# A change to a kernel

A Trainium2 kernel in raw Bass. Each change is traced through the code before it is run; then its result is given, and at the end why.

## The inputs

From the reference program:

~~~python
D_MODEL = 1024
BATCH = 1
SEQ = 512
DEPTH = 2
N_MEM = 256
XA_HEADS = 4
XA_HD = D_MODEL // XA_HEADS
W_A = D_MODEL
H_A = 8
HD_A = W_A // H_A
CONV_A = 4
C_RG = 8.0
W_B = D_MODEL // 2
POOL_WINDOWS = (2, 4, 8, 16)
G_B = len(POOL_WINDOWS)
HD_B = W_B // G_B
IN_AB = 2 * W_A + W_B
OUT_AB = W_A + W_B
CONV_C = 31
D_FF = 3 * D_MODEL
CONV_F = 3
EPS = 1e-6
N_EVEN = (DEPTH + 1) // 2
N_ODD = DEPTH // 2
DEPTH_2 = 1
GRID_W = 64
HEAD_DIM = 64
RWKV_HEADS = 8
RWKV_WIDTH = RWKV_HEADS * HEAD_DIM
DECAY_RANK = 64
ICLR_RANK = 64
GATE_RANK = 128
NA_HEADS = 8
NA_WIDTH = NA_HEADS * HEAD_DIM
NA_MAX_WIN_ROWS = 8
NA_WIN_COLS = 16
N_GROUPS = 4
EXPERTS_PER_GROUP = 8
N_EXPERTS = N_GROUPS * EXPERTS_PER_GROUP
D_EXPERT = 256
TOP_K_IN_GROUP = 2
RMS_EPS = 1e-6
GN_EPS = 64e-5
NEG_INF = -1e30
RWKV_COLS = 3 * RWKV_WIDTH + 2 * DECAY_RANK + 2 * ICLR_RANK + GATE_RANK
NA_COLS = 3 * NA_WIDTH
GATE_COLS = 2 * D_MODEL
IN_COLS = RWKV_COLS + NA_COLS + GATE_COLS
def setup_inputs(seed=0):
    out = dict(first_inputs(seed))
    for name, value in second_inputs(seed + 1).items():
        if name != "x":
            out[name + "_2"] = value
    return out
def setup_inputs(seed=0):
    import zlib
    import numpy as np
    out = dict(_drawn_inputs(seed))
    spreads = {}
    factors = {'a_gate_x_b': 4.694,
     'a_gate_a_b': 8.0,
     'c_b_pw1': 3.386,
     'c_ln_b': 3.149,
     'xa_norm': 4.07,
     'xa_mem_norm': 2.908,
     'lnx_g_2': 2.937,
     'lnx_b_2': 6.447,
     'q_gain_2': 8.0,
     'k_gain_2': 8.0,
     'rpb_2': 7.654,
     'b_gate_2': 8.0,
     'b_router_group_2': 46.943,
     'b_router_expert_2': 3.135}
    for name, (base, spread) in spreads.items():
        noise = np.random.default_rng([zlib.crc32(name.encode()), seed]).standard_normal(out[name].shape)
        drawn = base * np.exp(spread * noise) if base else spread * noise
        out[name] = __import__('jax').numpy.asarray(drawn.astype(out[name].dtype))
    for name, factor in factors.items():
        out[name] = (out[name] * factor).astype(out[name].dtype)
    return out
~~~

## The kernel

This version passes the check below. Parts that the changes do not touch are left out, as marked.

~~~python
from contextlib import ExitStack
import numpy as np
import concourse.bass as bass
from concourse import mybir
F32 = mybir.dt.float32
F32R = mybir.dt.float32r
U8 = mybir.dt.uint8
U32 = mybir.dt.uint32
ALU = mybir.AluOpType
ACT = mybir.ActivationFunctionType
AX_X = mybir.AxisListType.X
P = 128
D = 1024
S = 512
# ... lines 15 to 26 left out
HEAD = 64
# ... lines 28 to 32 left out
CHUNK = 64
# ... lines 34 to 36 left out
LEVELS = 6
# ... lines 38 to 57 left out
    at, n = {}, 0
    for key, _, _ in _vector_names():
        at[key] = n
# ... lines 61 to 63 left out
        at[key] = n
        n += taps * width // P
    for key in ("q_gain", "k_gain"):
        at[key] = n
        n += 1
    return at, n
def _plan():
    plan = [("ab_in", h) for h in range(8)] + [("pool_in", i) for i in range(2)]
    plan += [("ab_out_a", i) for i in range(4)] + [("ab_out_b", i) for i in range(2)]
    for l in range(DEPTH):
# ... lines 74 to 77 left out
        for p in range(3):
            plan += [(f"up{l}", 8 * p + i) for i in range(8)] + [(f"down{l}", 4 * p + i) for i in range(4)]
# ... lines 80 to 85 left out
def _consts():
    p = np.arange(P)
    c = {"ident": np.eye(P), "head_ones": (p[:, None] // HEAD == p[None, :] // HEAD)}
    t = np.arange(16)
    for g, w in enumerate(POOL_WINDOWS):
        c[f"pool{g}"] = np.broadcast_to(1.0 / np.minimum(t + 1, w), (P, 16))
    col = np.arange(GRID_W)
# ... lines 93 to 96 left out
    c["gn_eps"] = np.full((P, 1), GN_EPS)
    c["kk_eps"] = np.full((P, 1), 1e-12)
    c["ones"] = np.ones((P, P))
    c["seg8"] = np.broadcast_to((np.arange(32) % 8 != 0), (P, 32))
    c["seg4"] = np.broadcast_to((np.arange(16) % 4 != 0), (P, 16))
# ... lines 102 to 112 stand in the diff
    p = np.arange(P)
    c = {"before": p[:, None] < p[None, :], "one32": np.ones((P, 32)),
         "block": np.broadcast_to(np.arange(SPARE), (P, SPARE)),
         "expert": np.broadcast_to(np.arange(N_EXPERTS), (P, N_EXPERTS)),
         "above": np.broadcast_to(N_EXPERTS - 1.0 - np.arange(N_EXPERTS), (P, N_EXPERTS)),
         "row": p[:, None] + P * np.arange(3)[None, :],
# ... lines 119 to 130 stand in the diff
    for k, v in arrays.items():
        at[k] = (n, v.shape[1])
        n += v.shape[1]
    return at, n
class Line:
    counting = True
    def __init__(self, sem, step=1):
        self.sem, self.step, self.count, self.value = sem, step, 0, {}
    def mark(self, *event):
        self.count += self.step
        assert self.value.get(event, self.count) == self.count, event
        self.value[event] = self.count
        return self.sem, self.step
    def at(self, *event):
        return self.sem, (self.value.get(event, self.step) if Line.counting else self.value[event])
    def now(self):
        return self.sem, self.count
class Counting:
    def matmul(self, *args, **kw):
        return self
    transpose = activation = tensor_tensor = scalar_tensor_tensor = tensor_scalar = tensor_copy = matmul
    tensor_reduce = tensor_tensor_scan = copy_predicated = reciprocal = memset = matmul
    dma_start = indirect_dma_start = matmul
    def then_inc(self, *args):
        return self
    def wait_ge(self, *args):
        return self
def build(nc, stream, vectors, consts, rconsts, x_in, mem_in, gates_w, group_w, lora_w,
# ... lines 159 to 161 left out
    def line(name, step=1):
        lines.append(Line(stack.enter_context(nc.semaphore(name)), step))
# ... lines 164 to 166 left out
    def sb(ctx, name, shape, dt=F32):
        return ctx.enter_context(nc.sbuf_tensor(name, shape, dt))
# ... lines 169 to 177 left out
    bank = [stack.enter_context(nc.psum_tensor(f"bank{i}", [P, S], F32)) for i in range(8)]
    def const(name):
        a, n = c_at[name]
        return cst[:, a:a + n]
# ... lines 182 to 238 left out
        p_shift = sb(ph, "p_shift", [P, 2, S])
        p_mu0 = sb(ph, "p_mu0", [P, 15])
        p_rcol = sb(ph, "p_rstd_col", [P, 4])
        p_gain8 = sb(ph, "p_gain8", [P, 1])
    first_half.close()
# ... lines 244 to 250 stand in the diff
        rw_kk = sb(ph, "rw_kk", [P, S])
        rw_ksum = sb(ph, "rw_ksum", [P, 2, S])
        rw_tokV = sb(ph, "rw_tok_V", [P, 4, P])
        rw_tail = sb(ph, "rw_tail", [P, 2, S])
        rw = []
# ... lines 256 to 263 stand in the diff
        na_v = sb(ph, "na_v", [P, 4, RW])
        na_qk = sb(ph, "na_qk", [P, 2, S])
        na_bias = sb(ph, "na_bias", [P, 14, GRID_W])
        na_score = sb(ph, "na_score", [P, 4, S])
        na_pT = sb(ph, "na_pT", [P, 4, S])
# ... lines 269 to 318 left out
    pool_rw = [line(f"pool_rwkv{d}") for d in range(2)]
# ... lines 320 to 341 left out
    def take_bank(T, name, freed_by, *event):
        b = bank_turn[0] % 7
        assert bank_of.get(name, b) == b, name
        bank_turn[0] += 1
        if bank_freed[b]:
            T.wait_ge(*bank_freed[b][0].at(*bank_freed[b][1]))
        bank_freed[b] = (freed_by, event)
        bank_of[name] = b
        return bank[b]
    def held(*name):
        return bank[bank_of[name]]
# ... lines 353 to 364 left out
    def act_take(A, n):
        for m in new_splits(n):
# ... lines 367 to 369 left out
            A.activation(ring(m)["hi"][m % SLOTS][:, :], ring(m)["raw"][m % RAW][:, :],
                         ACT.Copy).then_inc(*w_hi.mark(m))
# ... lines 372 to 376 left out
    def matmul(T, out_ap, lhsT, rhs, first=True, last=True):
        return T.matmul(out_ap, lhsT, rhs, start=first, stop=last, skip_group_check=True)
# ... lines 379 to 382 left out
    def project(T, n, cols, c, acts, tiles, b, done, event, ready=None, width=S):
# ... lines 384 to 393 left out
        return V.scalar_tensor_tensor(out=out_ap, in0=in0, scalar=scalar, in1=in1, op0=op0, op1=op1)
    def ts(V, out_ap, a, s1, s2, op0, op1=None):
# ... lines 396 to 401 left out
    def act_norm_tile(A, i, j, x_ready, xg_free=None, square_free=None):
# ... lines 403 to 419 left out
    def pe_norm_sum(T, i, j, bank7_free=None):
# ... lines 421 to 423 left out
        matmul(T, bank[7][:, :], const("ones"), square[:, j % 2, :], j == 0, j == KT - 1).then_inc(
            *pe_norm.mark(i, "sum", j))
    def act_norm_root(A, i):
        A.wait_ge(*pe_norm.at(i, "sum", KT - 1))
        A.activation(root[:, :], bank[7][:, :], ACT.Sqrt, scale=1.0 / D, bias=const("eps")).then_inc(
# ... lines 429 to 434 left out
    def pe_out(T, units, cols, acts, tiles, done, tag, i=None, ready=None):
# ... lines 436 to 452 left out
    def dve_out(V, units, cols, done, added, tag, i=None, bias=None):
# ... lines 454 to 498 left out
        for half, (mine, ahead) in enumerate(ab_heads_of):
# ... lines 500 to 516 left out
        for half, (mine, ahead) in enumerate(ab_heads_of):
# ... lines 518 to 541 left out
    def act_mixer(A):
        A.wait_ge(*dve_ab.at("s"))
        A.activation(decay_e, decay_s, ACT.Exp, scale=-1.0).then_inc(*act_ab.mark("decay_exp"))
        for half, (mine, ahead) in enumerate(ab_heads_of):
# ... lines 546 to 581 left out
            for h4, h in enumerate(mine):
                A.wait_ge(*dve_ab.at("ya", h))
                A.activation(ab_y_hi[:, h, :], ab_gate[:, h4, :], ACT.Copy).then_inc(*act_ab.mark("y_hi", h))
        for n in units_of("ab_out_a", 4):
            act_take(A, n)
        for g in range(4):
            A.wait_ge(*pe_ab.at("xa", KT - 1))
            A.wait_ge(*dve_ab.at("grouped", g))
            A.activation(ab_y_hi[:, g, :], ab_ga[:, g, :], ACT.Copy).then_inc(*act_ab.mark("yb_hi", g))
# ... lines 591 to 623 left out
        for half, (mine, ahead) in enumerate(ab_heads_of):
# ... lines 625 to 716 left out
    def pe_xa_stage(T, l):
# ... lines 718 to 733 left out
        for u in range(4):
# ... lines 735 to 737 left out
            for t in range(2):
                b = take_bank(T, (l, "v", u, t), dve_xa, l, "v", u, t)
                rows = slice(t * P, (t + 1) * P)
# ... lines 741 to 904 left out
    def act_ffn(A, l):
        m, i = ffn[l], f_norm_before(l)
        A.wait_ge(*normed(i))
        for p in range(3):
            for j in range(KT):
# ... lines 910 to 920 left out
                A.activation(m["hi"][p % 2][:, j, :], m["u"][:, s, :], ACT.Copy).then_inc(*act_f.mark(l, "hi", ch))
# ... lines 922 to 961 left out
    def pe_conformer(T):
# ... lines 963 to 984 left out
        for j in range(KT):
            T.wait_ge(*act_c.at("square", j))
            matmul(T, b[:, :], const("ones"), square[:, j % 2, :], j == 0, j == KT - 1).then_inc(*pe_c.mark("var", j))
        pe_out(T, units_of("pw2", 4), 2 * P, (c_s_hi, c_s_lo), range(KT), pe_c, ("x",), 4,
               ready=lambda k: dve_c.at("s_lo", k))
    def act_conformer(A):
        A.wait_ge(*normed(3))
        n_diag = 0
        for j in range(KT):
# ... lines 994 to 1001 left out
            for k in c_order:
                if n_diag >= 4:
                    A.wait_ge(*pe_c.at("conv", n_diag - 4))
                A.activation(c_diag[:, n_diag % 4, :], const("ident"), ACT.Copy, scale=c_tap(j)(k)).then_inc(
# ... lines 1006 to 1008 left out
        A.activation(c_mu[:, :], held("c_mean")[:, :], ACT.Copy, scale=1.0 / D).then_inc(*act_c.mark("mean"))
# ... lines 1010 to 1015 left out
        A.activation(c_mu[:, :], held("c_var")[:, :], ACT.Sqrt, scale=1.0 / D, bias=const("eps")).then_inc(
            *act_c.mark("root"))
        for j in range(KT):
# ... lines 1019 to 1021 left out
            A.activation(c_s_hi[:, j, :], c_h[:, j, :], ACT.Copy).then_inc(*act_c.mark("s_hi", j))
# ... lines 1023 to 1114 left out
    def pe_second(T):
# ... lines 1116 to 1124 left out
        for u in range(2):
# ... lines 1126 to 1128 left out
            for t in range(4):
                rows = slice(t * P, (t + 1) * P)
# ... lines 1131 to 1136 left out
        for t in range(4):
            for c in range(2):
# ... lines 1139 to 1142 left out
                matmul(T, b[:, :], const("head_ones"), square[:, c, :]).then_inc(*pe_p.mark("qk_sum", t, c))
# ... lines 1144 to 1149 left out
    def act_second(A):
        A.wait_ge(*x_spilled.at("x"))
        for s, (name, u, c, mu) in enumerate(p_shifts):
# ... lines 1153 to 1157 left out
            A.activation(shift_target(s), p_shift[:, s % 2, :], ACT.Copy, scale=p_mu0[:, mu:mu + 1]).then_inc(
# ... lines 1159 to 1165 left out
        for t in range(4):
            act_take(A, place[("na_qk", t)])
            for c in range(2):
# ... lines 1169 to 1173 left out
                A.activation(root[:, :], held("qk_sum", t, c)[:, :], ACT.Sqrt, scale=1.0 / HEAD,
                             bias=const("eps")).then_inc(*act_p.mark("qk_root", t, c))
# ... lines 1176 to 1182 left out
    def dve_second(V):
# ... lines 1184 to 1188 left out
        ts(V, p_gain8[:, :], vcol("q_gain"), HEAD ** -0.5, None, ALU.mult).then_inc(*dve_p.mark("gain8"))
# ... lines 1190 to 1246 left out
                advance(dirs)
                advance(others)
            others.append(tail(t))
        while others:
            advance(others)
# ... lines 1252 to 1266 stand in the diff
    up_low = [(1, 0), (0, 1)]
    chunk_order = [list(range(8)), list(range(8))[::-1]]
    def rkv_of(t):
        return [rw_rkv[:, t % 2, m, :] for m in range(3)]
    def wait_second(E):
# ... lines 1272 to 1278 left out
    def sp_mixers(Y):
        wait_second(Y)
        Y.dma_start(rw_c[:, :], rconsts).then_inc(*rw_const_load.mark("constants"))
        Y.dma_start(rw_masks_f32, level_masks.rearrange("p m c -> p (m c)")).then_inc(*rw_const_load.mark("masks"))
        Y.dma_start(rw_up[:, :, :], lora_w).then_inc(*rw_const_load.mark("up"))
# ... lines 1284 to 1287 left out
        def tail(t):
            for step in range(TAIL_STEPS):
                if step == 4 and t + 2 < 4:
# ... lines 1291 to 1295 left out
        def attention():
            Y.dma_start(na_v[:, :, :], p_spill[36:40].rearrange("t p c -> p t c")).then_inc(*na_v_load.mark("v"))
            for t in range(4):
# ... lines 1299 to 1302 left out
                for par in range(2):
# ... lines 1304 to 1306 left out
                    for a in range(2):
                        Y.dma_start(na_bias[a * HEAD:(a + 1) * HEAD, :, :],
                                    bias_na[h, 1 - a:15 - a, :, :].rearrange("m q k -> q m k")).then_inc(
                            *na_bias_load[a].mark(h))
                    for step in range(6):
# ... lines 1312 to 1315 left out
    def pe_mixers(T):
        wait_second(T)
        T.wait_ge(*rw_const_load.at("up"))
        def quarter(t):
            T.wait_ge(*act_kk.at("square", t))
            b = take_bank(T, ("kk", t), act_kk, "root", t)
            matmul(T, b[:, :], const("head_ones"), rw_temps[0][0]).then_inc(*pe_kk.mark("sum", t))
            b = take_bank(T, ("tokV", t), act_kk, "tokV", t)
            T.wait_ge(*rkv_load[t % 2][2].at(t))
            for i in range(4):
                mm = T.transpose(b[:, i * P:(i + 1) * P], rkv_of(t)[2][:, i * P:(i + 1) * P], const("ident"))
            mm.then_inc(*pe_kk.mark("tokV", t))
            return [direction(t, d) for d in range(2)]
        def direction(t, d):
            done, by_act, by_dve = pe_rw[d], act_rw[d], dve_rw[d]
            one = rw[d]
            R, A_, B, K, Bh, Kh = [one[m][:, :] for m in ("R", "A", "B", "K", "Bh", "Kh")]
            rows, cols = slice(d * HEAD, (d + 1) * HEAD), slice(t * P, (t + 1) * P)
            b = take_bank(T, ("lw", t, d), by_act, "lw", t)
            matmul(T, b[:, :], rw_up[rows, 0, cols], wl[rows, :]).then_inc(*done.mark("lw", t))
            b = take_bank(T, ("a", t, d), by_act, "a", t)
            matmul(T, b[:, :], rw_up[rows, 1, cols], al[rows, :]).then_inc(*done.mark("a", t))
            yield
            yield
            b = take_bank(T, ("At", t, d), by_act, "At", t, 1)
            T.wait_ge(*by_dve.at("A", t))
            for i in range(4):
# ... lines 1343 to 1355 stand in the diff
            yield
            products("KA", K, A_, by_dve, "lak")
# ... lines 1358 to 1379 stand in the diff
                if l == 2:
                    products("KR", K, R, by_dve, "Lrk")
                if l == 3 or l == 4:
                    name, src = (("tokB", Bh), ("tokK", Kh))[l - 3]
                    b = take_bank(T, (name, t, d), by_act, name, t)
                    T.wait_ge(*pool_rw[d].at(name, t))
# ... lines 1386 to 1409 stand in the diff
            b_eo = [take_bank(T, ("MN", t, d, e), by_dve, "N", t, e) for e in range(2)]
            UW, tokB, tokK = one["UW"], one["tokB"], one["tokK"]
            for par in range(2):
                hc = slice(par * HEAD, (par + 1) * HEAD)
                for c in range(8):
                    i, rows, b = c // 2, slice((c % 2) * HEAD, (c % 2 + 1) * HEAD), b_eo[c % 2]
                    o, o2 = slice(i * HEAD, (i + 1) * HEAD), slice((4 + i) * HEAD, (5 + i) * HEAD)
                    matmul(T, b[hc, o], UW[rows, par, i, HEAD:P], tokB[rows, i, hc])
# ... lines 1418 to 1441 stand in the diff
                b = take_bank(T, ("S", t, d, step), by_dve, "S", t, step)
                c = order[step]
                T.wait_ge(*by_dve.at("S", t, step - 1))
                for par in range(2):
# ... lines 1446 to 1456 stand in the diff
        def tail(t):
            yield
            b = take_bank(T, ("tail_sum", t), dve_tail, "centred", t)
            T.wait_ge(*act_tail.at("y", t))
            matmul(T, b[:, :], const("head_ones"), rw_tail[:, 0, :]).then_inc(*pe_tail.mark("sum", t))
# ... lines 1462 to 1464 left out
            matmul(T, b[:, :], const("head_ones"), rw_tail[:, 1, :]).then_inc(*pe_tail.mark("var", t))
# ... lines 1466 to 1469 left out
            matmul(T, b[:, :], const("head_ones"), rw_ksum[:, t % 2, :]).then_inc(*pe_tail.mark("bonus", t))
# ... lines 1471 to 1473 left out
        def attention():
            for h in range(8):
                t, hc = h // 2, slice((h % 2) * HEAD, (h % 2 + 1) * HEAD)
                yield
                for qt in range(4):
# ... lines 1479 to 1482 left out
                    matmul(T, b[:, :], na_qk[hc, 0, qt * P:(qt + 1) * P], na_qk[hc, 1, :]).then_inc(
# ... lines 1484 to 1487 left out
                for k in range(4):
                    b = take_bank(T, ("na_t", h, k), act_na, "pT", h, k)
                    for qt in range(4):
                        if k == 0:
                            T.wait_ge(*dve_na.at("p", h, qt))
                        mm = T.transpose(b[:, qt * P:(qt + 1) * P], na_score[:, qt, k * P:(k + 1) * P], const("ident"))
# ... lines 1494 to 1500 left out
                for k in range(4):
                    T.wait_ge(*act_na.at("pT", h, k))
                    mm = matmul(T, b[hc, :], na_v[:, k, h * HEAD:(h + 1) * HEAD], na_pT[:, k, :], k == 0, k == 3)
                mm.then_inc(*pe_na.mark("out", h))
        side_by_side(quarter, tail, attention)
    def act_mixers(A):
        wait_second(A)
        A.wait_ge(*rw_const_load.at("up"))
        A.wait_ge(*dve_kk.at("masks"))
        def quarter(t):
            if t:
                for d in range(2):
                    A.wait_ge(*pe_rw[d].at("y", t - 1))
                    A.wait_ge(*pool_rw[d].at("MT", t - 1))
# ... lines 1515 to 1518 left out
            A.activation(rw_temps[0][2], held("kk", t)[:, :], ACT.Sqrt, scale=1.0, bias=const("kk_eps")).then_inc(
                *act_kk.mark("root", t))
            A.wait_ge(*pe_kk.at("tokV", t))
            A.activation(rw_tokV[:, :, :], quad(held("tokV", t)), ACT.Copy).then_inc(*act_kk.mark("tokV", t))
            return [direction(t, d) for d in range(2)]
        def direction(t, d):
            done, by_pe, by_dve = act_rw[d], pe_rw[d], dve_rw[d]
# ... lines 1526 to 1529 left out
            A.wait_ge(*by_pe.at("lw", t))
            A.wait_ge(*dve_kk.at("kk", t))
            A.activation(t0, held("lw", t, d)[:, :], ACT.Sigmoid, bias=vcol(w0, t)).then_inc(*done.mark("lw", t))
            A.wait_ge(*by_pe.at("a", t))
            A.activation(t1, held("a", t, d)[:, :], ACT.Sigmoid, bias=vcol(a0, t)).then_inc(*done.mark("a", t))
            yield
            A.wait_ge(*by_dve.at("cumulative", t))
            A.wait_ge(*by_dve.at("rest", t))
            A.activation(one["DC"][:, :], by_chunk(t2)[:, :, CHUNK - 1], ACT.Exp).then_inc(*done.mark("DC", t))
            A.activation(one["R"][:, :], dR, ACT.Exp).then_inc(*done.mark("R", t))
            A.activation(one["A"][:, :], dA, ACT.Exp).then_inc(*done.mark("A", t))
            A.activation(one["B"][:, :], dR, ACT.Exp, scale=-1.0).then_inc(*done.mark("B", t))
            A.wait_ge(*by_dve.at("B", t))
            A.activation(dH, dH, ACT.Exp).then_inc(*done.mark("H", t))
            yield
            A.wait_ge(*by_pe.at("At", t))
# ... lines 1546 to 1565 stand in the diff
                    A.wait_ge(*by_pe.at(name, t))
                    A.activation(one[name][:, :, :], quad(held(name, t, d)), ACT.Copy).then_inc(*done.mark(name, t))
                yield
            for par in range(2):
                A.wait_ge(*by_pe.at("UW", t, par))
                A.activation(one["UW"][:, par, :, :], quad(held("UW", t, d, par)), ACT.Copy).then_inc(
                    *done.mark("UW", t, par))
            yield
            for step in range(8):
                yield
        def tail(t):
# ... lines 1577 to 1579 left out
            A.activation(rw_tail[:, 0, :], bank[7][:, :], ACT.Copy).then_inc(*act_tail.mark("y", t))
# ... lines 1581 to 1585 left out
            A.activation(rw_tail[:, 1, :], held("tail_var", t)[:, :], ACT.Sqrt, scale=1.0 / HEAD,
                         bias=const("gn_eps")).then_inc(*act_tail.mark("root", t))
            for step in range(TAIL_STEPS - 2):
                yield
        def attention():
            for h in range(8):
                hc = slice((h % 2) * HEAD, (h % 2 + 1) * HEAD)
# ... lines 1593 to 1603 left out
                for k in range(4):
                    A.wait_ge(*pe_na.at("t", h, k))
                    A.activation(na_pT[:, k, :], held("na_t", h, k)[:, :], ACT.Copy).then_inc(
# ... lines 1607 to 1613 left out
                A.activation(na_out[hc, :], held("na_o", h)[hc, :], ACT.Copy).then_inc(*act_na.mark("out", h))
        side_by_side(quarter, tail, attention)
    def dve_mixers(V):
        wait_second(V)
        V.wait_ge(*rw_const_load.at("up"))
        V.tensor_copy(rw_masks[:, :, :].rearrange("p m c -> p (m c)"), rw_masks_f32).then_inc(*dve_kk.mark("masks"))
# ... lines 1620 to 1622 left out
        def quarter(t):
            if t:
                for d in range(2):
                    V.wait_ge(*pe_rw[d].at("y", t - 1))
                    V.wait_ge(*pool_rw[d].at("MT", t - 1))
# ... lines 1628 to 1634 left out
        def direction(t, d):
            done, by_pe, by_act = dve_rw[d], pe_rw[d], act_rw[d]
# ... lines 1637 to 1639 left out
            R, A_, B, K, Bh, Kh = [one[m][:, :] for m in ("R", "A", "B", "K", "Bh", "Kh")]
            MT, N_, St = one["MT"], one["N"], one["S"]
            t0, t1, t2, t3 = rw_temps[d]
            up, low = up_low[d]
# ... lines 1644 to 1646 left out
            V.wait_ge(*by_act.at("a", t))
# ... lines 1648 to 1654 left out
            V.tensor_tensor_scan(t2, rconst("reset"), t0, 0.0, ALU.mult, ALU.add).then_inc(*done.mark("cumulative", t))
            V.wait_ge(*done.now())
            V.tensor_tensor(t3, t2, t0, ALU.subtract).then_inc(*done.mark("before", t))
            total = by_chunk(t2)[:, :, CHUNK - 1:CHUNK].to_broadcast([P, 8, CHUNK])
# ... lines 1659 to 1664 left out
            V.wait_ge(*by_act.at("R", t))
            V.tensor_tensor(R, R, r_, ALU.mult).then_inc(*done.mark("R", t))
            V.wait_ge(*by_act.at("A", t))
            stt(V, A_, A_, -1.0, kk, ALU.mult, ALU.mult).then_inc(*done.mark("A", t))
            V.wait_ge(*by_act.at("B", t))
# ... lines 1670 to 1706 stand in the diff
            V.wait_ge(*pool_rw[d].at("MT", t))
            for e in range(2):
                mn = held("MN", t, d, e)[:, :].rearrange("p (m c j) -> p m c j", m=2, c=4)
                V.tensor_tensor(even_odd(MT[:, :, :])[:, e], even_odd(MT[:, :, :])[:, e], mn[:, 0], ALU.add).then_inc(
# ... lines 1711 to 1717 stand in the diff
                yield
                c, c_next = order[step], order[step + 1]
                V.wait_ge(*by_pe.at("S", t, step))
                if step == 0:
                    V.wait_ge(*done.at("N", t, 1))
                V.tensor_tensor(St[:, c_next, :], held("S", t, d, step)[:, 0:HEAD], N_[:, c, :], ALU.add).then_inc(
                    *done.mark("S", t, step))
            yield
        def tail(t):
# ... lines 1727 to 1730 left out
            stt(V, yt, held("tail_sum", t)[:, :], -1.0 / HEAD, yt, ALU.mult, ALU.add).then_inc(
# ... lines 1732 to 1740 left out
            V.wait_ge(*pool_rw[1].at("ksum", t))
# ... lines 1742 to 1751 left out
        def attention():
            for h in range(8):
                yield
                for qt in range(4):
                    st = na_stat[:, qt, :]
                    rows = na_bias[:, 6 - 2 * qt:14 - 2 * qt, :].rearrange("p m k -> p (m k)")
# ... lines 1758 to 1761 left out
                    V.tensor_tensor(na_score[:, qt, :], held("na_s", h, qt)[:, :], rows, ALU.add).then_inc(
# ... lines 1763 to 1779 left out
    def pool_mixers(G):
        wait_second(G)
        G.wait_ge(*rw_const_load.at("up"))
        def quarter(t):
            return [direction(t, d) for d in range(2)]
        def direction(t, d):
            done, by_act, by_dve = pool_rw[d], act_rw[d], dve_rw[d]
# ... lines 1787 to 1790 left out
            G.wait_ge(*by_dve.at("kd", t))
# ... lines 1792 to 1797 left out
            else:
                G.wait_ge(*pool_rw[0].at("ksum", t))
                G.tensor_tensor(ksum, ksum, Kh, ALU.add).then_inc(*done.mark("ksum", t))
            G.wait_ge(*by_act.at("H", t))
            G.wait_ge(*done.now())
# ... lines 1803 to 1810 stand in the diff
                *done.mark("MT", t))
            for step in range(DIR_STEPS - 1):
                yield
        def tail(t):
            for step in range(TAIL_STEPS):
                yield
        def attention():
            for h in range(8):
                for a in range(2):
                    G.wait_ge(*na_bias_load[a].at(h))
                G.tensor_tensor(na_bias[:, :, :], na_bias[:, :, :],
                                const("na_mask").unsqueeze(1).to_broadcast([P, 14, GRID_W]), ALU.add).then_inc(
                    *pool_na.mark("bias", h))
                for step in range(6):
# ... lines 1825 to 1867 left out
    def act_combine(A):
        wait_mixers(A)
        for side, name in enumerate(("o_rwkv", "o_na")):
# ... lines 1871 to 1873 left out
            for k in range(4):
                A.activation(mix_y_hi[:, k, :], mix_y[:, side, k, :], ACT.Copy).then_inc(*act_mix.mark("y_hi", side, k))
            for half in range(2):
                act_take(A, place[(name, half)])
                if side:
                    for j in range(4 * half, 4 * half + 4):
                        A.wait_ge(*dve_mix.at("sum", j))
                        A.activation(mix_z_hi[:, j, :], mix_gate[:, j % 4, :], ACT.Copy).then_inc(
# ... lines 1882 to 1964 left out
        row = (3 * e + u) * P
# ... lines 1966 to 1971 left out
    def sp_experts(Y):
# ... lines 1973 to 1981 left out
        for t in range(4):
            Y.dma_start(h_rows[t * P:(t + 1) * P, :], row_of(t, slice(0, D))).then_inc(*h_store.mark(t))
# ... lines 1984 to 2001 left out
    def pe_rows_of_tile(T, j):
# ... lines 2003 to 2006 left out
        mm.then_inc(*pe_e.mark("rows", j))
    def pe_turn_rows(T, k):
        T.wait_ge(*row_load[k % ROWS_AHEAD].at(k))
        for half in range(2):
# ... lines 2011 to 2019 left out
        for half, m in enumerate(gate_at(k)):
# ... lines 2021 to 2040 left out
        for half in range(2):
# ... lines 2042 to 2090 left out
    def act_rows_of_tile(A, j):
        i = j % 2
        A.wait_ge(*(pe_e.at("rows", j - 2) if j >= 2 else pe_e.at("logits")))
        A.activation(square[:, i, :], x[:, j, :], ACT.Identity, scale=vcol("norm2_g", j)).then_inc(*act_e.mark("h", j))
        A.wait_ge(*pe_e.at("rows", j))
# ... lines 2096 to 2099 left out
    def act_use(A, m):
        for n in unit_splits(m):
# ... lines 2102 to 2107 left out
            A.activation(e_hi_of(n)[:, :], e_raws[n % RAWS], ACT.Copy).then_inc(*e_hi.mark(n))
    def act_turn_rows(A, k):
        for half in range(2):
# ... lines 2111 to 2113 left out
            A.activation(e_h_hi[:, k % 2, 4 * half:4 * half + 4, :],
                         held("turn", k, half)[:, :].rearrange("p (k c) -> p k c", k=4), ACT.Copy).then_inc(
                *act_e.mark("h_hi", k, half))
    def act_experts(A):
# ... lines 2118 to 2128 left out
        for k in range(BLOCKS + 1):
# ... lines 2130 to 2139 left out
            if k >= 1:
# ... lines 2141 to 2144 left out
                A.activation(e_y_row[:, (k - 1) % 2, 0:S], held("down", k - 1, 0)[:, :], ACT.Copy).then_inc(
                    *act_e.mark("y", k - 1))
            if k < BLOCKS:
                A.wait_ge(*pe_e.at("turn_he", k))
                A.activation(e_he_hi[:, k % 2, :, :],
                             held("turn_he", k)[:, 0:2 * P].rearrange("p (k c) -> p k c", k=2), ACT.Copy).then_inc(
# ... lines 2151 to 2157 left out
    def dve_first_of(V, name, dst, values, top, n, seg, tmp_ap):
# ... lines 2159 to 2161 left out
        V.tensor_tensor_scan(flat(tmp_ap), const(seg), flat(dst), 0.0, ALU.mult, ALU.add).then_inc(
# ... lines 2163 to 2217 left out
        for c, one in enumerate((r_one1, r_one2)):
# ... lines 2219 to 2222 left out
        V.tensor_tensor(r_both, r_choice[0], r_choice[1], ALU.add).then_inc(*dve_e.mark("both"))
# ... lines 2224 to 2261 left out
        V.tensor_tensor(sq3, econst("block").unsqueeze(2).to_broadcast([P, SPARE, 32]),
                        r_ended.unsqueeze(1).to_broadcast([P, SPARE, 32]), ALU.is_ge).then_inc(*dve_e.mark("owners"))
# ... lines 2264 to 2269 left out
            V.tensor_tensor(e_w_index[:, :, u], r_owner, econst("row")[:, u:u + 1].to_broadcast([P, SPARE]),
                            ALU.add).then_inc(*dve_e.mark("w_index", u))
# ... lines 2272 to 2277 left out
        for half in range(2):
# ... lines 2279 to 2320 left out
    def pool_gather(G, dst, src, index, limit=None):
# ... lines 2322 to 2324 left out
        return G.indirect_dma_start(dst, None, src, at_rows, bounds_check=limit, oob_is_err=False)
# ... lines 2326 to 2423 left out
        for one in lines:
# ... lines 2425 to 2436 left out
def _unit_arrays(inp):
# ... lines 2438 to 2451 left out
    for l in range(DEPTH):
        for m in "kvqo":
            w[f"w{m}{l}"] = pack(inp[f"xa_w{m}"][l], 2 * P)
        up = inp["f_w_up"][l]
# ... lines 2456 to 2475 left out
    return np.stack([w[name][i] for name, i in _plan()])
# ... lines 2477 to 2480 left out
    return np.concatenate([gate_up, down], axis=1).reshape(-1, UNIT)
# ... lines 2482 to 2533 left out
~~~

## The check

Each version is built for the chip and then run in the instruction-level simulator with its race detector on. The run must end, and the outputs must be finite and agree with the reference within bounds. A version can fail by a data race, a semaphore race, a deadlock, NaN or inf, wrong values, a read of memory that it has not written, or a refusal by the build. The simulator fills memory that was never written with NaN and refuses most reads of bytes that still belong to an earlier tile. The race detector takes semaphore waits and drains, with what follows from them, as order. Queue order serves between TensorE's matmuls and transposes, except in the row-tile case below; on another engine it does not order a compute instruction's write after an earlier compute instruction's read, whatever the distance. It also counts as data races, when nothing orders them, two engines on one PSUM bank and 32-partition quadrant, reads included; two matmuls from different row tiles of one tiling mode into one bank and quadrant; and two Pool instructions in which different Q7 cores both read or both write the same 16 partitions, the cores being counted from each operand's start partition. A wait on an engine's compute instruction covers its earlier compute instructions. Most reads of SBUF or PSUM bytes last written under another tensor's name are refused, padding included.

## Change 1, to the kernel above

~~~diff
--- before.py
+++ after.py
@@ -102,11 +102,10 @@
     return {k: np.ascontiguousarray(v, np.float32) for k, v in c.items()}
 def _rwkv_consts():
     p = np.arange(P)
-    t, s = p[:, None], p[None, :]
-    same = t // CHUNK == s // CHUNK
-    c = {"ident2": (t % HEAD == np.arange(HEAD)[None, :])}
-    c["strict0"], c["incl0"] = same & (t > s), same & (t >= s)
-    c["strict1"], c["incl1"] = same & (t < s), same & (t <= s)
+    t, s = p[:, None] % CHUNK, np.arange(CHUNK)[None, :]
+    c = {"ident2": t == s}
+    c["strict0"], c["incl0"] = t > s, t >= s
+    c["strict1"], c["incl1"] = t < s, t <= s
     c["reset"] = np.broadcast_to(np.arange(S) % CHUNK != 0, (P, S))
     return {k: np.ascontiguousarray(v, np.float32) for k, v in c.items()}
 def _expert_consts():
@@ -119,12 +118,12 @@
          "token": p[:, None] + P * np.arange(4)[None, :]}
     return {k: np.ascontiguousarray(v, np.float32) for k, v in c.items()}
 def _level_masks():
-    t, s = np.arange(P)[:, None], np.arange(P)[None, :]
+    t, s = np.arange(P)[:, None] % CHUNK, np.arange(CHUNK)[None, :]
     masks = []
     for l in range(LEVELS):
         half = 1 << l
         block = (t // (2 * half) == s // (2 * half)) & (t // half > s // half)
-        masks += [block, block.T]
+        masks += [block, (t // (2 * half) == s // (2 * half)) & (t // half < s // half)]
     return np.ascontiguousarray(np.stack(masks, axis=1).astype(np.float32))
 def _places(arrays):
     at, n = {}, 0
@@ -244,7 +243,7 @@
     with ExitStack() as ph:
         rc_at, n_rc = _places(_rwkv_consts())
         rw_c = sb(ph, "rw_constants", [P, n_rc])
-        rw_masks = sb(ph, "rw_level_masks", [P, 2 * LEVELS, P], U8)
+        rw_masks = sb(ph, "rw_level_masks", [P, 2 * LEVELS, HEAD], U8)
         rw_up = sb(ph, "rw_lora_w", [P, 3, RW])
         rw_omka = sb(ph, "rw_omka", [P, 4])
         rw_rkv = sb(ph, "rw_rkv", [P, 2, 3, S])
@@ -256,8 +255,8 @@
         for d in range(2):
             one = {m: sb(ph, f"rw_{m}{d}", [P, S]) for m in ("R", "A", "B", "K", "Bh", "Kh")}
             one.update({f"tok{m}": sb(ph, f"rw_tok{m}{d}", [P, 4, P]) for m in "BK"})
-            one.update({m: sb(ph, f"rw_{m}{d}", [P, 2, 4, P]) for m in
-                        ("GA", "UW", "LT", "X", "XT", "U", "Lrb", "Lrk")})
+            one.update({m: sb(ph, f"rw_{m}{d}", [P, 2, 4, P]) for m in ("GA", "UW")})
+            one.update({m: sb(ph, f"rw_{m}{d}", [P, 8, HEAD]) for m in ("LT", "X", "XT", "U", "Lrb", "Lrk")})
             one.update({m: sb(ph, f"rw_{m}{d}", [P, 8, HEAD]) for m in ("MT", "N", "S")})
             one["DC"] = sb(ph, f"rw_DC{d}", [P, 8])
             rw.append(one)
@@ -1252,15 +1251,23 @@
     def rconst(name):
         a, n = rc_at[name]
         return rw_c[:, a:a + n]
-    def four(ap):
-        return ap.unsqueeze(1).to_broadcast([P, 4, P])
+    def block_at(par, e, i):
+        return 4 * (par ^ e) + i
+    def half_rows(e):
+        return slice(e * CHUNK, (e + 1) * CHUNK)
+    def repeated(ap, n):
+        return ap.unsqueeze(1).to_broadcast([P, n, HEAD])
+    def blocks(b, n):
+        return b[:, 0:n * HEAD].rearrange("p (n c) -> p n c", c=HEAD)
+    def fours(q):
+        return slice(4 * q, 4 * q + 4)
     def quad(b):
         return b[:, :].rearrange("p (t c) -> p t c", t=4)
     def by_chunk(ap):
         return ap.rearrange("p (c t) -> p c t", t=CHUNK)
     def even_odd(ap):
         return ap.rearrange("p (i e) j -> p e i j", e=2)
-    rw_masks_f32 = x[:, 3:6, :].rearrange("p a b -> p (a b)")
+    rw_masks_f32 = x[:, 3:5, :].rearrange("p a b -> p (a b)")[:, 0:2 * LEVELS * HEAD]
     rw_temps = [[x[:, 3, :], x[:, 4, :], x[:, 5, :], x[:, 6, :]],
                 [x[:, 7, :], square[:, 0, :], square[:, 1, :], root[:, :]]]
     wl, al, gl = x[:, 0, :], x[:, 1, :], x[:, 2, :]
@@ -1343,13 +1350,19 @@
                 mm = T.transpose(b[:, i * P:(i + 1) * P], A_[:, i * P:(i + 1) * P], const("ident"))
             mm.then_inc(*done.mark("At", t))
             def products(name, lhs, rhs, freed_by, freed):
-                for par in range(2):
-                    b = take_bank(T, (name, t, d, par), freed_by, freed, t, par)
-                    rows = slice(par * HEAD, (par + 1) * HEAD)
+                for q in range(2):
+                    b = take_bank(T, (name, t, d, q), freed_by, freed, t, q)
                     for i in range(4):
-                        c = slice(i * P, (i + 1) * P)
-                        mm = matmul(T, b[:, c], lhs[rows, c], rhs[rows, c])
-                    mm.then_inc(*done.mark(name, t, par))
+                        for e in range(2):
+                            rows, c = half_rows(q ^ e), half_rows(2 * i + e)
+                            mm = matmul(T, b[half_rows(e), i * HEAD:(i + 1) * HEAD], lhs[rows, c], rhs[rows, c])
+                    mm.then_inc(*done.mark(name, t, q))
+            def block_products(b, lhs, rhs):
+                for n in range(8):
+                    for e in range(2):
+                        mm = matmul(T, b[half_rows(e), n * HEAD:(n + 1) * HEAD], one[lhs][half_rows(e), n, :],
+                                    one[rhs][half_rows(e), n, :])
+                return mm
             T.wait_ge(*by_dve.at("B", t))
             products("AB", A_, B, by_dve, "X0")
             products("BA", B, A_, by_act, "LT")
@@ -1358,22 +1371,22 @@
             yield
             b = take_bank(T, ("G", t, d), by_act, "G", t)
             T.wait_ge(*act_kk.at("tokV", t))
+            for q in range(2):
+                T.wait_ge(*by_dve.at("lak", t, q))
             for par in range(2):
-                T.wait_ge(*by_dve.at("lak", t, par))
                 for i in range(4):
-                    mm = matmul(T, b[:, (4 * par + i) * HEAD:(4 * par + i + 1) * HEAD], one["U"][:, par, i, :],
-                                rw_tokV[:, i, par * HEAD:(par + 1) * HEAD])
+                    for e in range(2):
+                        mm = matmul(T, b[half_rows(e), (4 * par + i) * HEAD:(4 * par + i + 1) * HEAD],
+                                    one["U"][half_rows(e), block_at(par, e, i), :],
+                                    rw_tokV[half_rows(e), i, par * HEAD:(par + 1) * HEAD])
             mm.then_inc(*done.mark("G", t))
             for l in range(1, LEVELS):
-                for par in range(2):
-                    b = take_bank(T, ("U", t, d, l, par), by_act, "U", t, l, par)
-                    if l == 1:
-                        T.wait_ge(*by_act.at("LT", t, par))
-                    else:
-                        T.wait_ge(*by_dve.at("XT", t, l - 1, par))
-                    for i in range(4):
-                        mm = matmul(T, b[:, i * P:(i + 1) * P], one["LT"][:, par, i, :], one["X"][:, par, i, :])
-                    mm.then_inc(*done.mark("U", t, l, par))
+                b = take_bank(T, ("U", t, d, l), by_act, "U", t, l)
+                if l == 1:
+                    T.wait_ge(*by_act.at("LT", t, 1))
+                else:
+                    T.wait_ge(*by_dve.at("XT", t, l - 1))
+                block_products(b, "LT", "X").then_inc(*done.mark("U", t, l))
                 yield
                 if l == 1:
                     products("BR", B, R, by_dve, "Lrb")
@@ -1386,24 +1399,21 @@
                     for i in range(4):
                         mm = T.transpose(b[:, i * P:(i + 1) * P], src[:, i * P:(i + 1) * P], const("ident"))
                     mm.then_inc(*done.mark(name, t))
-                for par in range(2):
-                    T.wait_ge(*by_act.at("U", t, l, par))
-                    if l < LEVELS - 1:
-                        b = take_bank(T, ("X", t, d, l, par), by_dve, "X", t, l, par)
-                        for i in range(4):
-                            mm = matmul(T, b[:, i * P:(i + 1) * P], one["XT"][:, par, i, :], one["U"][:, par, i, :])
-                        mm.then_inc(*done.mark("X", t, l, par))
-                    b = take_bank(T, ("XT", t, d, l, par), by_dve, "XT", t, l, par)
-                    for i in range(4):
-                        mm = matmul(T, b[:, i * P:(i + 1) * P], one["U"][:, par, i, :], one["XT"][:, par, i, :])
-                    mm.then_inc(*done.mark("XT", t, l, par))
+                T.wait_ge(*by_act.at("U", t, l))
+                if l < LEVELS - 1:
+                    b = take_bank(T, ("X", t, d, l), by_dve, "X", t, l)
+                    block_products(b, "XT", "U").then_inc(*done.mark("X", t, l))
+                b = take_bank(T, ("XT", t, d, l), by_dve, "XT", t, l)
+                block_products(b, "U", "XT").then_inc(*done.mark("XT", t, l))
                 yield
+            T.wait_ge(*by_dve.at("XT", t, LEVELS - 1))
+            T.wait_ge(*by_act.at("G", t))
             for par in range(2):
                 b = take_bank(T, ("UW", t, d, par), by_act, "UW", t, par)
-                T.wait_ge(*by_dve.at("XT", t, LEVELS - 1, par))
-                T.wait_ge(*by_act.at("G", t))
                 for i in range(4):
-                    mm = matmul(T, b[:, i * P:(i + 1) * P], one["XT"][:, par, i, :], one["GA"][:, par, i, :])
+                    for e in range(2):
+                        mm = matmul(T, b[half_rows(e), i * P:(i + 1) * P], one["XT"][half_rows(e), block_at(par, e, i), :],
+                                    one["GA"][half_rows(e), par, i, :])
                 mm.then_inc(*done.mark("UW", t, par))
             yield
             T.wait_ge(*by_act.at("UW", t, 1))
@@ -1418,24 +1428,28 @@
                     matmul(T, b[hc, o2], tokB[rows, i, hc], UW[rows, par, i, 0:HEAD], True, False)
                     mm = matmul(T, b[hc, o2], tokK[rows, i, hc], rw_tokV[rows, i, hc], False, True)
             mm.then_inc(*done.mark("MN", t))
-            b = take_bank(T, ("Z", t, d), by_dve, "Z", t)
-            for par in range(2):
-                T.wait_ge(*by_dve.at("Lrb", t, par))
-                for i in range(4):
-                    mm = matmul(T, b[par * HEAD:(par + 1) * HEAD, i * P:(i + 1) * P], UW[:, par, i, HEAD:P],
-                                one["Lrb"][:, par, i, :])
-            mm.then_inc(*done.mark("Z", t))
             opened = d == 1
             if not opened:
                 T.wait_ge(*(act_tail.at("y", t - 1) if t else act_norm.at(7, "root")))
-            for par in range(2):
-                hc = slice(par * HEAD, (par + 1) * HEAD)
-                T.wait_ge(*by_dve.at("Lrk", t, par))
+            def y_within(q):
+                T.wait_ge(*by_dve.at("Lrk", t, q))
                 for i in range(4):
-                    o = slice(i * P, (i + 1) * P)
-                    matmul(T, bank[7][hc, o], UW[:, par, i, 0:HEAD], one["Lrb"][:, par, i, :],
-                           not opened and i == 0, False)
-                    matmul(T, bank[7][hc, o], rw_tokV[:, i, hc], one["Lrk"][:, par, i, :], False, False)
+                    for e in range(2):
+                        par, n = q ^ e, 4 * q + i
+                        hc, o = half_rows(par), half_rows(2 * i + e)
+                        matmul(T, bank[7][hc, o], UW[half_rows(e), par, i, 0:HEAD], one["Lrb"][half_rows(e), n, :],
+                               not opened and q == 0 and i == 0, False)
+                        matmul(T, bank[7][hc, o], rw_tokV[half_rows(e), i, hc], one["Lrk"][half_rows(e), n, :],
+                               False, False)
+            y_within(0)
+            b_z = [take_bank(T, ("Z", t, d, e), by_dve, "Z", t, e) for e in range(2)]
+            for q in range(2):
+                for i in range(4):
+                    for e in range(2):
+                        par, n = q ^ e, 4 * q + i
+                        mm = matmul(T, b_z[e][half_rows(par), i * HEAD:(i + 1) * HEAD], UW[half_rows(e), par, i, HEAD:P],
+                                    one["Lrb"][half_rows(e), n, :])
+            mm.then_inc(*done.mark("Z", t))
             order = chunk_order[d]
             for step in range(7):
                 yield
@@ -1446,11 +1460,13 @@
                     hc = slice(par * HEAD, (par + 1) * HEAD)
                     mm = matmul(T, b[hc, 0:HEAD], one["MT"][hc, c, :], one["S"][hc, c, :])
                 mm.then_inc(*done.mark("S", t, step))
+                if step == 1:
+                    y_within(1)
             yield
             T.wait_ge(*by_dve.at("S", t, 6))
-            for par in range(2):
-                hc = slice(par * HEAD, (par + 1) * HEAD)
-                for c in range(8):
+            for c in range(8):
+                for par in range(2):
+                    hc = slice(par * HEAD, (par + 1) * HEAD)
                     o = slice(c * CHUNK, (c + 1) * CHUNK)
                     mm = matmul(T, bank[7][hc, o], one["S"][hc, c, :], R[hc, o], False, d == 1 and c == 7)
             mm.then_inc(*done.mark("y", t))
@@ -1546,20 +1562,18 @@
             for par in range(2):
                 A.activation(one["GA"][:, par, :, HEAD:P], quad(held("At", t, d))[:, :, par * HEAD:(par + 1) * HEAD],
                              ACT.Copy).then_inc(*done.mark("At", t, par))
-            for par in range(2):
-                A.wait_ge(*by_dve.at("XT", t, 0, par))
-                A.activation(one["LT"][:, par, :, :], quad(held("BA", t, d, par)), ACT.Copy).then_inc(
-                    *done.mark("LT", t, par))
+            for q in range(2):
+                A.wait_ge(*by_dve.at("XT0", t, q))
+                A.activation(one["LT"][:, fours(q), :], blocks(held("BA", t, d, q), 4), ACT.Copy).then_inc(
+                    *done.mark("LT", t, q))
             yield
             yield
             A.wait_ge(*by_pe.at("G", t))
             A.activation(one["GA"][:, :, :, 0:HEAD], held("G", t, d)[:, :].rearrange("p (a t c) -> p a t c", a=2, t=4),
                          ACT.Copy).then_inc(*done.mark("G", t))
             for l in range(1, LEVELS):
-                for par in range(2):
-                    A.wait_ge(*by_pe.at("U", t, l, par))
-                    A.activation(one["U"][:, par, :, :], quad(held("U", t, d, l, par)), ACT.Copy).then_inc(
-                        *done.mark("U", t, l, par))
+                A.wait_ge(*by_pe.at("U", t, l))
+                A.activation(one["U"][:, :, :], blocks(held("U", t, d, l), 8), ACT.Copy).then_inc(*done.mark("U", t, l))
                 yield
                 if l == 3 or l == 4:
                     name = ("tokB", "tokK")[l - 3]
@@ -1670,37 +1684,36 @@
             V.tensor_tensor(K, B, Kh, ALU.mult).then_inc(*done.mark("K", t))
             V.tensor_tensor(B, B, Bh, ALU.mult).then_inc(*done.mark("B", t))
             yield
-            for par in range(2):
-                V.wait_ge(*by_pe.at("AB", t, par))
-                V.wait_ge(*pool_rw[d].at("XT", t, 1))
-                V.copy_predicated(one["X"][:, par, :, :], four(rw_masks[:, low, :]),
-                                  quad(held("AB", t, d, par))).then_inc(*done.mark("X0", t, par))
-            for par in range(2):
-                V.wait_ge(*by_pe.at("BA", t, par))
-                V.copy_predicated(one["XT"][:, par, :, :], four(rw_masks[:, up, :]),
-                                  quad(held("BA", t, d, par))).then_inc(*done.mark("XT", t, 0, par))
-            yield
-            for par in range(2):
-                V.wait_ge(*by_pe.at("KA", t, par))
-                V.tensor_tensor(one["U"][:, par, :, :], quad(held("KA", t, d, par)), four(rconst(f"strict{up}")),
-                                ALU.mult).then_inc(*done.mark("lak", t, par))
+            for q in range(2):
+                V.wait_ge(*by_pe.at("AB", t, q))
+                V.wait_ge(*pool_rw[d].at("XT", t))
+                V.copy_predicated(one["X"][:, fours(q), :], repeated(rw_masks[:, low, :], 4),
+                                  blocks(held("AB", t, d, q), 4)).then_inc(*done.mark("X0", t, q))
+            for q in range(2):
+                V.wait_ge(*by_pe.at("BA", t, q))
+                V.copy_predicated(one["XT"][:, fours(q), :], repeated(rw_masks[:, up, :], 4),
+                                  blocks(held("BA", t, d, q), 4)).then_inc(*done.mark("XT0", t, q))
+            yield
+            for q in range(2):
+                V.wait_ge(*by_pe.at("KA", t, q))
+                V.tensor_tensor(one["U"][:, fours(q), :], blocks(held("KA", t, d, q), 4),
+                                repeated(rconst(f"strict{up}"), 4), ALU.mult).then_inc(*done.mark("lak", t, q))
             yield
             for l in range(1, LEVELS):
                 yield
                 if l == 1 or l == 2:
                     name, product = (("Lrb", "BR"), ("Lrk", "KR"))[l - 1]
-                    for par in range(2):
-                        V.wait_ge(*by_pe.at(product, t, par))
-                        V.tensor_tensor(one[name][:, par, :, :], quad(held(product, t, d, par)),
-                                        four(rconst(f"incl{up}")), ALU.mult).then_inc(*done.mark(name, t, par))
-                for par in range(2):
-                    if l < LEVELS - 1:
-                        V.wait_ge(*by_pe.at("X", t, l, par))
-                        V.copy_predicated(one["X"][:, par, :, :], four(rw_masks[:, 2 * l + low, :]),
-                                          quad(held("X", t, d, l, par))).then_inc(*done.mark("X", t, l, par))
-                    V.wait_ge(*by_pe.at("XT", t, l, par))
-                    V.copy_predicated(one["XT"][:, par, :, :], four(rw_masks[:, 2 * l + up, :]),
-                                      quad(held("XT", t, d, l, par))).then_inc(*done.mark("XT", t, l, par))
+                    for q in range(2):
+                        V.wait_ge(*by_pe.at(product, t, q))
+                        V.tensor_tensor(one[name][:, fours(q), :], blocks(held(product, t, d, q), 4),
+                                        repeated(rconst(f"incl{up}"), 4), ALU.mult).then_inc(*done.mark(name, t, q))
+                if l < LEVELS - 1:
+                    V.wait_ge(*by_pe.at("X", t, l))
+                    V.copy_predicated(one["X"][:, :, :], repeated(rw_masks[:, 2 * l + low, :], 8),
+                                      blocks(held("X", t, d, l), 8)).then_inc(*done.mark("X", t, l))
+                V.wait_ge(*by_pe.at("XT", t, l))
+                V.copy_predicated(one["XT"][:, :, :], repeated(rw_masks[:, 2 * l + up, :], 8),
+                                  blocks(held("XT", t, d, l), 8)).then_inc(*done.mark("XT", t, l))
                 yield
             yield
             V.wait_ge(*by_pe.at("MN", t))
@@ -1711,7 +1724,9 @@
                     *done.mark("MT", t, e))
                 V.tensor_copy(even_odd(N_[:, :, :])[:, e], mn[:, 1]).then_inc(*done.mark("N", t, e))
             V.wait_ge(*by_pe.at("Z", t))
-            V.tensor_tensor(R, R, held("Z", t, d)[:, :], ALU.add).then_inc(*done.mark("Z", t))
+            for e in range(2):
+                chunks = R.rearrange("p (i e c) -> p e i c", e=2, c=CHUNK)[:, e]
+                V.tensor_tensor(chunks, chunks, blocks(held("Z", t, d, e), 4), ALU.add).then_inc(*done.mark("Z", t, e))
             order = chunk_order[d]
             V.memset(St[:, order[0], :], 0.0).then_inc(*done.mark("S", t, -1))
             for step in range(7):
@@ -1803,8 +1818,7 @@
             G.tensor_tensor(Kh, Kh, dH, ALU.mult).then_inc(*done.mark("tokK", t))
             G.tensor_tensor(Bh, Bh, dH, ALU.mult).then_inc(*done.mark("tokB", t))
             for m in ("X", "XT"):
-                for par in range(2):
-                    G.tensor_copy(one[m][:, par, :, :], four(const("ident"))).then_inc(*done.mark(m, t, par))
+                G.tensor_copy(one[m][:, :, :], repeated(rconst("ident2"), 8)).then_inc(*done.mark(m, t))
             G.wait_ge(*by_act.at("DC", t))
             G.tensor_tensor(one["MT"][:, :, :], rconst("ident2").unsqueeze(1).to_broadcast([P, 8, HEAD]),
                             one["DC"][:, :].unsqueeze(2).to_broadcast([P, 8, HEAD]), ALU.mult).then_inc(
~~~

### Trace

1. Hunks in order.
- `_rwkv_consts`, `_level_masks`: masks go from [128,128] to [128,64], with rows taken modulo CHUNK.
- `rw_masks` becomes [P,12,64] U8. LT, X, XT, U, Lrb and Lrk become [P,8,64].
- Helpers `block_at`, `half_rows`, `repeated`, `blocks`, `fours`; `rw_masks_f32` is cut to 768 columns.
- PE: `products` by q, `block_products`, G, levels 1..5, UW, Z on two banks, `y_within(0)` and `y_within(1)` on bank 7, y with its loops swapped.
- ACT: LT by q, U one instruction per level.
- DVE: X0, XT0, lak, Lrb, Lrk, X, XT, and Z in two adds.
- Pool: identity copies into X and XT, with marks `("X", t)` and `("XT", t)`.

2. Masks. Old `strict0` was `same & (t > s)`; inside a chunk, with both indices modulo 64, it is `t > s`. The widest level has half 32, so 2*half = 64 is one chunk. Old `block.T` is `s//half > t//half` in the same double block; the new line is `t // half < s // half`. The values agree. `ident2` is [128,64], and `_places` takes widths from `v.shape[1]`. The DMA moves 12*64 = 768 floats into `x[:, 3:5, :]`, which holds 1024. The declaration of `level_masks` is left out. DVE copies 768 to 768.

3. Block layout. In `products`, `rows = half_rows(q ^ e)`, `c = half_rows(2 * i + e)`, and the output is half e, column block i. For q=1, i=2, e=0: head 1, chunk 4, lower half, block 6 after `fours(1)`. `block_at(par=1, e=0, i=2)` = 4*1+2 = 6. For e=1, par=1: 4*0+i, and q=0 with e=1 is head 1. Both map back correctly.

4. Could two row tiles meet in one bank and quadrant inside `products`? Bank q, half e takes row tile q^e: with q=0 half 0 has tile 0 and half 1 has tile 1; with q=1 they swap. Each half of a bank sees one tile. `block_products`, G and UW read half e and write half e. Z writes `b_z[e][half_rows(par)]` from tile e, so bank e has tile e only, which explains two banks. A reused bank passes through `T.wait_ge(*bank_freed[b]...)`, whose reader waited for the earlier matmuls. Operands of every matmul share a start partition, 0 or 64.

5. Bank 7 is the hard case. `y_within(0)`: half par from tile par. `y_within(1)`: par = 1^e, so half par from tile 1-par. The last y: half par from tile par again. Queue order does not serve between these, so semaphores must.
- `y_within(1)` follows step 1, whose `T.wait_ge(*by_dve.at("S", t, step - 1))` is S 0. DVE marks S 0 after `V.wait_ge(*by_pe.at("S", t, step))` with step 0. That PE mark comes after `y_within(0)`, and a wait covers earlier instructions.
- The other direction shares bank 7. Both generators have the same yields; with `advance(dirs)` stepping them in turn, PE issues d0 y_within(0), d1 y_within(0), d0 S 0, d1 S 0, then d0 step 1. The wait at d0 step 1 therefore covers d1's `y_within(0)` too. A placement at step 0 would not have covered it. The body of `advance` is left out.
- Last y of d0 waits S 6, which follows PE S 6 of d0, issued five rounds after d1's `y_within(1)`. Covered.

6. Accumulation bits in bank 7. For d=0, q=0, i=0: e=0 starts half 0 at chunk 0, e=1 starts half 1 at chunk 1. The Trainium skill's PSUM page says the start clears the whole bank over the written quadrants, so other columns overwrite at first touch and add afterwards. Each half gets one start, before any other matmul there; the tokV matmul has first False and adds. Half 0 gets even chunks from q=0, odd from q=1, and y adds to all. d=1 never starts. The `act_tail.at("y", t - 1)` wait still precedes the opening, so ACT's read is over.

7. Do removed waits leave an operand unready? `y_within(0)` waits Lrk 0; DVE marked Lrb 0 and 1 before it, so Z's read of both Lrb halves is covered. `y_within(1)` waits Lrk 1. U level 1 waits LT 1 alone: ACT marked LT 0 earlier, and `by_dve.at("XT0", t, q)` for q=1 follows X0 0, X0 1 and XT0 0. G waits both lak halves. UW waits XT 5 and G, with At earlier on ACT.

8. Overwrites. ACT writes U at level l after PE U l; at l=1 that follows G, the reader of lak in U, and at l=2 it follows XT 1, the reader of U. DVE writes X after PE X l, which follows U l, the reader of X. DVE writes XT after PE XT l, the last reader. Pool's copies into X and XT for t follow `by_dve.at("kd", t)`; DVE's quarter waited `pe y` of t-1. DVE waits pool `("XT", t)`, marked after X. Lines of the pool start are partly left out.

9. PSUM readers. Bank BA q is read by DVE for XT0 and by ACT for LT; ACT waits XT0 of the same q, so the two do not coincide. Its tenant is released by LT q, the later reader. The events AB/X0, KA/lak, BR/Lrb, KR/Lrk, U, X, XT and Z,e all match marks in form.

10. Banks and deadlock. The MN segment now takes 4 banks per direction, 8 per round against 7 in rotation. Number from MN d0: 1,2; Z d0 3,4; MN d1 5,6; Z d1 7,8. Take 8 waits for take 1, freed by N of d0, which DVE reaches before waiting for Z d0; no cycle. Take 7 waits for the last take of the prior round. The old level segments took up to 6 per direction, 12 per round, so such waits were already met; the exact phase against attention is left out in part.

11. Z on DVE. `R.rearrange("p (i e c) -> p e i c")[:, e]` is [128,4,64], matching `blocks(..., 4)`; Z block i of bank e is chunk 2i+e. One PSUM input is read, and R was last read by KR, covered by PE Z. The y matmul waits S 6, after both Z marks. All 256 columns used of each Z bank, on both halves, are written.

12. Space and operands. Six tensors shrink from 4 KiB to 2 KiB per direction. Pool's copies into X and XT read only `ident2` in SBUF. ACT and DVE read 256 or 512 columns, all written.

13. Weighing. No fault was met in the printed lines. The riskiest access is `y_within(1)` on bank 7 from the opposite row tile, closed by the S 0 wait at step 1 and, for y, by the S 6 wait. What remains is unseen references to renamed events and the phase of bank takes. The forecast is a pass.

Verdict before the run: it passes the check (chance of passing: 85 in 100).

### Result

The version passed the check. It also gave the right result on a Trainium2 chip.

## Why change 1 passed

A near version failed with a data race:

~~~text
PsumBankConflict: PSUM bank conflict (core 0): PE WRITE(bank7) and the earlier PE WRITE(bank7) both use PSUM bank 7, partitions 64-95, and nothing orders them: the earlier instruction is PE instruction #8681 and engine PE is only synchronized with PE instructions through #8607. PSUM collision: two Tensor Engine matmuls from different row tiles (stationary operands at SBUF partitions 64 and 0, tiling mode 64x64) write the same PSUM bank quadrant (partitions 64-127 and 64-127) without ordering. The PE array runs different row tiles of one tiling mode concurrently; on trn2 this is NRT error 1004 (PSUM_COLLISION) at 4 or more fp32 columns per matmul and silently wrong sums at 1-2 columns.
[cut]
~~~

From that version to this one:

~~~diff
--- before.py
+++ after.py
@@ -1451,5 +1451,4 @@
                                     one["Lrb"][half_rows(e), n, :])
             mm.then_inc(*done.mark("Z", t))
-            y_within(1)
             order = chunk_order[d]
             for step in range(7):
@@ -1462,4 +1461,6 @@
                     mm = matmul(T, b[hc, 0:HEAD], one["MT"][hc, c, :], one["S"][hc, c, :])
                 mm.then_inc(*done.mark("S", t, step))
+                if step == 1:
+                    y_within(1)
             yield
             T.wait_ge(*by_dve.at("S", t, 6))
~~~

The riskiest place is bank 7, where `y_within(q)` writes half `par = q ^ e` from row tile e. So `y_within(0)` and `y_within(1)` write the same half from opposite row tiles. The deciding rule is in the task's check, the PSUM page and the message: different row tiles of one tiling mode into one bank and quadrant need an order that the TensorE queue does not give.

The order comes from placing `y_within(1)` under `if step == 1:`. That step first runs `T.wait_ge(*by_dve.at("S", t, step - 1))`, the wait on S 0. DVE marks S 0 only after `V.wait_ge(*by_pe.at("S", t, step))` for step 0, and that matmul is issued after `y_within(0)`. A wait covers the engine's earlier instructions, so `y_within(0)` is finished. The final y goes back to tile par and is held by `T.wait_ge(*by_dve.at("S", t, 6))`.

The near version called `y_within(1)` right after the Z mark, with no wait on anything later than `y_within(0)`. Its message fits: PE writes to bank7 from SBUF partitions 64 and 0, PE synchronized only through #8607 and the earlier write #8681. The pair is likely `y_within(0)` against `y_within(1)`; the message names no source lines.

The trace in hindsight. The forecast was right. Step 5 decided it, with the S 0 wait at step 1 and the S 6 wait before y. Its claim about the other direction's `y_within(0)` rests on the left-out body of `advance`.

Step 10's "Number from MN d0: 1,2; Z d0 3,4; MN d1 5,6; Z d1 7,8" agrees with the printed takes. The code has `yield` and `T.wait_ge(*by_act.at("UW", t, 1))` ahead of the MN takes, then two MN and two Z takes with no yield, so the order holds if no tail or attention take falls between the directions; the printed `advance(dirs)` ahead of `advance(others)` suggests that, but the body of `advance` is left out.

The pass settles the doubts over renamed events and bank phase for the simulator; the chip also gave the right result.

To carry over. When matmuls are split into 64-row tiles of one tiling mode that accumulate into one PSUM bank, check each bank half for writes from both row tiles and find the wait or explicit drain that separates them; TensorE queue order does not.
